# A change to a kernel

A Trainium2 kernel in raw Bass. Each change is traced through the code before it is run; then its result is given, and at the end why.

## The inputs

From the reference program:

~~~python
D_MODEL = 1024
BATCH = 1
SEQ = 256
DEPTH = 2
N_MIXERS = 2
N_CONV_LAYERS = (DEPTH + 1) // 2
N_MLA_LAYERS = DEPTH // 2
N_DENSE_LAYERS = (DEPTH + 1) // 2
N_MOE_LAYERS = DEPTH // 2
CONV_WIDTH = 3
N_HEADS = 8
QK_NOPE_DIM = 128
QK_ROPE_DIM = 64
QK_HEAD_DIM = QK_NOPE_DIM + QK_ROPE_DIM
V_HEAD_DIM = 128
Q_LORA_RANK = 384
KV_LORA_RANK = 256
ROPE_THETA = 10000.0
Q_BLOCK = 128
D_FF_DENSE = 2816
N_EXPERTS = 8
TOP_K = 2
D_FF_EXPERT = 2048
EPS = 1e-6
N_A_LAYERS = (DEPTH + N_MIXERS - 1) // N_MIXERS
N_B_LAYERS = DEPTH // N_MIXERS
ATTN_HEAD_DIM = 128
ATTN_HEADS = D_MODEL // ATTN_HEAD_DIM
MOBA_BLOCK = 256
MOBA_TOPK = 3
Q_CHUNK = 128
SSM_EXPAND = 2
SSM_D_INNER = SSM_EXPAND * D_MODEL
SSM_HEAD_DIM = 64
SSM_HEADS = SSM_D_INNER // SSM_HEAD_DIM
SSM_GROUPS = 8
SSM_HEADS_PER_GROUP = SSM_HEADS // SSM_GROUPS
SSM_STATE = 128
SSM_CONV = 4
SSM_CHUNK = 128
SSM_CONV_DIM = SSM_D_INNER + 2 * SSM_GROUPS * SSM_STATE
D_FF = 2816
_drawn_inputs = setup_inputs
def setup_inputs(seed=0):
    out = dict(first_inputs(seed))
    for name, value in second_inputs(seed + 1).items():
        if name != "x":
            out[name + "_2"] = value
    return out
def setup_inputs(seed=0):
    import zlib
    import numpy as np
    out = dict(_drawn_inputs(seed))
    spreads = {}
    factors = {'mla_q_a_norm': 8.0,
     'mla_kv_a_norm': 5.093,
     'mla_q_norm': 8.0,
     'mla_k_norm': 6.369,
     'attn_q_norm_2': 5.921,
     'attn_k_norm_2': 6.226,
     'ssm_conv_b_2': 3.164,
     'ffn2_norm_2': 5.463,
     'ssm_d_2': 2.784,
     'ssm_norm_2': 10.627}
    for name, (base, spread) in spreads.items():
        noise = np.random.default_rng([zlib.crc32(name.encode()), seed]).standard_normal(out[name].shape)
        drawn = base * np.exp(spread * noise) if base else spread * noise
        out[name] = __import__('jax').numpy.asarray(drawn.astype(out[name].dtype))
    for name, factor in factors.items():
        out[name] = (out[name] * factor).astype(out[name].dtype)
    return out
~~~

## The kernel

This version passes the check below. Parts that the changes do not touch are left out, as marked.

~~~python
import numpy as np
import concourse.bass as bass
from concourse import mybir
from concourse.alu_op_type import AluOpType as ALU
from contextlib import ExitStack
F32 = mybir.dt.float32
F32R = mybir.dt.float32r
I32 = mybir.dt.int32
ACT = mybir.ActivationFunctionType
AX = mybir.AxisListType
P = 128
SEQ = 256
NT = SEQ // P
D = 1024
KT = D // P
# ... lines 16 to 20 left out
EXPERTS = 8
FC = 256
# ... lines 23 to 37 left out
def program(nc, a, out):
    ctx = ExitStack()
    with ctx:
        def sb(name, shape, dt=F32):
            return ctx.enter_context(nc.sbuf_tensor(name, shape, dt))
        def sem(name):
            return ctx.enter_context(nc.semaphore(name))
# ... lines 45 to 52 left out
        actA_hi = sb("actA_hi", [P, KT, SEQ], F32R)
        actA_lo = sb("actA_lo", [P, KT, SEQ], F32R)
        actB_hi = sb("actB_hi", [P, KT, SEQ], F32R)
        actB_lo = sb("actB_lo", [P, KT, SEQ], F32R)
        hT_hi = sb("hT_hi", [P, 2 * SEQ], F32R)
        hT_lo = sb("hT_lo", [P, 2 * SEQ], F32R)
        h_tok = sb("h_tok", [P, NT, FC])
        silu_g = sb("silu_g", [P, NT, FC])
# ... lines 61 to 66 left out
        n_rstd = sb("n_rstd", [P, 10, NT])
# ... lines 68 to 79 left out
        gates = sb("gates", [P, NT, EXPERTS])
# ... lines 81 to 88 left out
        acc = ctx.enter_context(nc.psum_tensor("acc", [P, 4, 512], F32))
        gu = ctx.enter_context(nc.psum_tensor("gu", [P, 2, 512], F32))
        tp = ctx.enter_context(nc.psum_tensor("tp", [P, 2, 512], F32))
        banks6 = [acc[:, 0], acc[:, 1], acc[:, 2], acc[:, 3], gu[:, 0], gu[:, 1]]
# ... lines 93 to 108 left out
        norm_sum = sem("norm_sum")
        norm_rstd = sem("norm_rstd")
        norm_tok = sem("norm_tok")
        tp_full = sem("tp_full")
# ... lines 113 to 118 stand in the diff
        V_FFN1, V_MIX2, V_FFN2 = (0, 61), (0, 77), (0, 93)
        V_SCONV, V_SBIAS, V_SNORM = (1, 0), (2, 0), (2, 32)
        def col(v, n):
            return vecs[:, v[0], v[1] + n:v[1] + n + 1]
# ... lines 123 to 126 left out
        class Stage:
            def __init__(self, kind, kw):
                self.kind = kind
                self.s0, self.u0, self.h0, self.x0, self.c0, self.m = [count[k] for k in (
                    "slab", "tp", "hi", "x", "chunk", "norm")]
                self.gate, self.up, self.down, self.C = kw.get("gate"), kw.get("up"), kw.get("down"), kw.get("C")
                self.scale, self.experts, self.gates = kw.get("scale"), kw.get("experts"), kw.get("gates")
# ... lines 134 to 140 left out
                self.before = self.after = None
        stages = []
        count = dict(slab=0, tp=0, hi=0, x=0, chunk=0, norm=0)
        def stage(kind, slabs=0, tp=0, hi=0, x=0, chunk=0, norm=0, **kw):
            f = Stage(kind, kw)
            for k, n in zip(("slab", "tp", "hi", "x", "chunk", "norm"), (slabs, tp, hi, x, chunk, norm)):
                count[k] += n
            stages.append(f)
        def ffn_stage(gate, up, down, scale, experts=1, gates=None):
            C = gate.shape[-1] // FC
            stage("ffn", slabs=3 * C * experts, tp=C * experts, hi=C * experts, x=2 * experts, chunk=C * experts,
# ... lines 152 to 168 left out
        A, B = (actA_hi, actA_lo), (actB_hi, actB_lo)
# ... lines 170 to 228 left out
        stages_used = stages
        for f, after in zip(stages, stages[1:]):
            if after.kind == "attention":
                f.attention = after
        for before, f, after in zip([None] + stages[:-1], stages, stages[1:] + [None]):
# ... lines 234 to 309 left out
        banks_pair = [acc[:, 0:2, :], acc[:, 2:4, :], gu[:, :, :]]
# ... lines 311 to 315 left out
        def positions(e, f, fn):
# ... lines 317 to 319 left out
            if f.experts > 1:
                with e.Fori(0, f.experts - 1) as ex:
                    for k in range(2, 3 * C + 2):
                        fn(k, 0, ex)
                for k in range(2, 3 * C):
                    fn(k, 0, f.experts - 1)
                return
            trips = (C - 1) // 2 - (f is stages_used[-1])
            with e.Fori(0, trips) as i:
                for k in range(2, 8):
                    fn(k, i, 0)
            for k in range(2 + 6 * trips, 3 * C):
                fn(k, 0, 0)
        def ffn_kind(f, k, ex):
            if k < 2:
                return ("up_a", "up_b")[k], 0
# ... lines 336 to 341 stand in the diff
                    fn(k, ex, first, last, parity)
            body(0, True, False, 0)
            with e.Fori(0, EXPERTS // 2 - 1) as i:
                body(2 * i + 1, False, False, 1)
                body(2 * i + 2, False, False, 0)
            body(EXPERTS - 1, False, True, 1)
# ... lines 348 to 355 left out
        def _(sp):
# ... lines 357 to 360 left out
            def in_cols(w, c0, n, kts):
                kh = (kts[0] + kts[-1] + 1) // 2 if len(kts) > 1 else None
                def halves(slot):
                    v = slot[:, 0:len(kts) * n].rearrange("p (k n) -> p k n", n=n)
                    src = w.rearrange("(k p) n -> p k n", p=P)
                    if kh is None:
                        h = n // 2
                        return [(v[:, :, 0:h], src[:, kts[0]:kts[-1] + 1, c0:c0 + h]),
                                (v[:, :, h:n], src[:, kts[0]:kts[-1] + 1, c0 + h:c0 + n])]
                    a0 = kh - kts[0]
                    cols = slice(c0, c0 + n) if isinstance(c0, int) else bass.ds(c0, n)
# ... lines 372 to 374 left out
            def ffn_loads(f):
                def at(k, i, ex):
# ... lines 377 to 381 left out
                    def halves(slot):
# ... lines 383 to 386 left out
                        k0 = 0 if kind == "up_a" else 4
# ... lines 388 to 396 left out
            for f in stages_used:
                if f.kind == "conv_in":
                    for n in range(12):
                        c0 = (1024, 2048, 0)[n % 3] + 256 * (n // 3)
# ... lines 401 to 434 left out
            for n in range(2):
                cs = slice(512 * n, 512 * (n + 1))
                sp.wait_ge(x_ready, x_total - 1 + n)
                sp.dma_start(out.rearrange("(t p) d -> p t d", p=P)[:, :, cs], x[:, :, cs]).then_inc(out_done, 16)
            sp.wait_ge(out_done, 32)
        @block.gpsimd
        def _(pool):
            def root(f):
# ... lines 443 to 445 left out
                pool.tensor_tensor(n_rstd[:, f.m, :], n_ms[:, f.m, :], n_half[:, 0:NT], ALU.pow).then_inc(norm_rstd, 1)
# ... lines 447 to 476 left out
            for f in stages_used:
                if f.kind == "router":
                    for e in range(EXPERTS):
                        pool.memset(rank8[:, :, e:e + 1], float(EXPERTS - e)).then_inc(rank_ready, 1)
# ... lines 481 to 520 left out
        def _(act):
            def split_hi(base, k, i, per):
# ... lines 523 to 525 left out
                act.activation(whi[:, n0 % SPLIT], raw[:, n0 % RAW], ACT.Copy).then_inc(slab_hi, 1)
# ... lines 527 to 536 left out
            def norm_hi(f, bs):
                v, g0 = f.gain
                for b in bs:
                    act.wait_ge(tp_full, f.u0 + b + 1)
                    for j in range(2):
                        r = act.activation(actA_hi[:, 2 * b + j, :], tp[:, (f.u0 + b) % 2, j * SEQ:(j + 1) * SEQ],
                                           ACT.Copy, scale=col(v, g0 + 2 * b + j))
                    r.then_inc(tp_hi, 1)
            def norm_early(f):
                if f is not None:
                    norm_hi(f, (0, 1))
            def norm_late(f):
                if f is not None:
                    norm_hi(f, (2, 3))
                    squares(f)
            def norm(f):
# ... lines 553 to 557 left out
                    norm_hi(f, (0, 1))
                if not f.late:
                    norm_hi(f, (2, 3))
                    if f.deferred:
# ... lines 562 to 568 stand in the diff
                    kind, c = ffn_kind(f, k, ex)
                    ahead(f.s0, k, i, C // 2 * ex)
                    if k == 0:
                        norm_late(f.before)
# ... lines 573 to 587 stand in the diff
                C = f.C
                v, g0 = V_FFN, KT
                def operand(e, kt, parity):
                    if kt == 0:
                        act.wait_ge(gathered, e + 1)
                    r = act.activation(xg_hi[parity][:, kt * P:(kt + 1) * P],
                                       acc[:, 2 + kt // 4, (kt % 4) * P:(kt % 4 + 1) * P], ACT.Copy, scale=col(v, g0 + kt))
                    if kt % 4 == 3:
                        r.then_inc(xg_hi_done, 1)
                def result(e):
                    act.activation(yg, acc[:, 0:2, :], ACT.Copy).then_inc(yg_done, 1)
                def at(k, ex, first, last, parity):
                    kind, c = ffn_kind(f, k, ex)
                    ahead(f.s0, k, 0, C // 2 * ex)
                    if k == 2 and not first:
                        used(act, f.s0, 1, 0, C // 2 * ex)
# ... lines 604 to 610 stand in the diff
                        bank = tp[:, (f.u0 + t) % 2]
                        if t == 3:
                            act.activation(put, bank[:, 2 * P:4 * P], ACT.Copy)
                        act.activation(hT_hi[:, 0:2 * P], bank[:, 0:2 * P], ACT.Copy).then_inc(tp_hi, 1)
# ... lines 615 to 620 left out
                used(act, f.s0, 3 * C * EXPERTS - 1)
                result(EXPERTS - 1)
# ... lines 623 to 632 left out
            def heads_scaled(f, w, t):
                act.wait_ge(f.sems["qk_root"], w + 1)
                for h in range(HEADS):
                    v = f.mem["qk"][w][:, t, h, 0:QK_NOPE if f.n == 1 and w else f.Dh]
                    r = act.activation(v, v, ACT.Copy, scale=qk_rstd[:, w, t * HEADS + h:t * HEADS + h + 1])
                r.then_inc(f.sems["qk_scaled"], 1)
            def attention(f):
# ... lines 640 to 663 left out
                for h in range(HEADS + 1):
                    if h < HEADS:
                        act.wait_ge(q["head_pT"], h + 1)
                        act.activation(mem["pT"][:, h * 384:(h + 1) * 384], gu[:, h % 2, 0:384],
                                       ACT.Copy).then_inc(q["head_pcopy"], 1)
                    if h:
                        act.wait_ge(q["head_o"], h)
                        act.activation(actB_hi[:, h - 1, :], acc[:, (h - 1) % 4, 0:SEQ], ACT.Copy).then_inc(q["head_ohi"], 1)
            def ssm_in(f):
                def silu_conv(p):
                    act.wait_ge(sx_conv, p + 1)
                    if 2 <= p < 8:
                        act.wait_ge(tp_full, f.u0 + p - 1)
# ... lines 677 to 680 left out
                for n in range(25):
                    ahead(f.s0, n)
                    if n == 0:
# ... lines 684 to 686 left out
                        act.activation(dt_heads, gu[0:SSM_HEADS, 0, 0:SEQ], ACT.Copy).then_inc(dt_copied, 1)
                    elif n <= 16:
# ... lines 689 to 698 left out
                        if p == 1:
                            act.wait_ge(dt_ready, 1)
                            act.activation(dt_exp, dt_abs, ACT.Exp, scale=-1.0).then_inc(dt_e, 1)
                    if n == 17:
# ... lines 703 to 706 left out
                        act.wait_ge(tp_full, f.u0 + 8)
                        act.drain()
                    if n >= 17 and (n - 17) % 2:
                        c = (n - 17) // 2
                        used(act, f.s0, n)
                        act.activation(ssm_z[:, :, 512 * c:512 * (c + 1)], banks_pair[(c + 2) % 3], ACT.Silu).then_inc(sz_silu, 1)
            def ssd(f):
# ... lines 714 to 719 left out
                for n in range(16):
# ... lines 721 to 727 left out
                    act.activation(cb_buf[n % 2], gu[:, 0, 0:P], ACT.Copy).then_inc(sd_cbe, 1)
# ... lines 729 to 734 left out
                    if t == 1:
                        act.wait_ge(sd_y, n)
                        act.activation(state, gu[:, 1, 0:256], ACT.Copy).then_inc(sd_st, 1)
# ... lines 738 to 741 left out
            def ssm_out(f):
                def hi(b):
                    act.wait_ge(tp_full, f.u0 + b + 1)
# ... lines 745 to 748 left out
                    r.then_inc(tp_hi, 1)
# ... lines 750 to 757 left out
            def tables():
# ... lines 759 to 762 left out
                act.activation(router_hi[:, :], router_w[:, :], ACT.Copy).then_inc(router_split, 1)
# ... lines 764 to 775 left out
            for f in stages_used[1:]:
# ... lines 777 to 782 left out
                elif f.kind == "router":
                    act.wait_ge(norm_rstd, f.m)
                    act.wait_ge(router_logits, 1)
                    act.activation(logits_T, acc[0:EXPERTS, 0, 0:SEQ], ACT.Copy).then_inc(router_copied, 1)
# ... lines 787 to 797 left out
                elif f.kind == "mla_down":
                    for n in range(4):
# ... lines 800 to 803 left out
                        if n % 2:
                            c = n // 2
                            used(act, f.s0, n)
                            for t in range(NT):
                                r = act.activation(mla_dn[:, t, 352 * c:352 * (c + 1)], (gu, acc)[c][:, t, 0:352], ACT.Copy,
                                                   scale=n_rstd[:, f.m - 1, t:t + 1])
                            r.then_inc(lat_full, 1)
                    for b in range(3):
                        act.wait_ge(tp_full, f.u0 + b + 1)
# ... lines 813 to 816 left out
                        r.then_inc(tp_hi, 1)
# ... lines 818 to 822 left out
                elif f.kind == "mla_up":
                    for n in range(7):
# ... lines 825 to 833 left out
                        if n < 3:
                            for t in range(NT):
                                r = act.activation(area(1408 + 1536 * t + 512 * n, 512), bank[:, t], ACT.Copy,
                                                   scale=rms[:, t:t + 1])
                        else:
                            for t in range(NT):
                                kv = bank[:, t].rearrange("p (h n) -> p h n", h=2)
                                h0 = 2 * (n - 3)
                                act.activation(mla_qk[1][:, t, h0:h0 + 2, 0:QK_NOPE], kv[:, :, 0:HEAD], ACT.Copy,
                                               scale=rms[:, t:t + 1])
# ... lines 844 to 853 left out
                elif f.kind == "qkv":
                    for n in range(12):
# ... lines 856 to 859 left out
                        if n % 2:
                            c = n // 2
                            used(act, f.s0, n)
                            for t in range(NT):
                                r = act.activation(qkv[:, t, 512 * c:512 * (c + 1)], banks_pair[(c + 2) % 3][:, t], ACT.Copy,
                                                   scale=n_rstd[:, f.m - 1, t:t + 1])
# ... lines 866 to 871 left out
                elif f.kind == "conv_in":
                    for n in range(12):
                        ahead(f.s0, n)
                        g = n // 3
                        if n % 3 == 0:
                            used(act, f.s0, n)
                            act.activation(cT, banks6[n % 3], ACT.Copy).then_inc(conv_c, 1)
                        if n % 3 == 2:
                            act.wait_ge(conv_g, g + 1)
                            act.activation(actB_hi[:, 2 * g:2 * g + 2, :].rearrange("p b n -> p (b n)"), gT,
                                           ACT.Copy).then_inc(conv_hi, 1)
# ... lines 883 to 891 left out
        def _(dve):
# ... lines 893 to 900 left out
            def norm_lo(f, bs):
                v, g0 = f.gain
                for b in bs:
                    dve.wait_ge(tp_hi, f.h0 + b + 1)
                    for j in range(2):
                        r = dve.scalar_tensor_tensor(actA_lo[:, 2 * b + j, :], tp[:, (f.u0 + b) % 2, j * SEQ:(j + 1) * SEQ],
                                                     col(v, g0 + 2 * b + j),
                                                     actA_hi[:, 2 * b + j, :].bitcast(F32), ALU.mult, ALU.subtract)
                    r.then_inc(tp_read, 1)
            def norm_early(f):
                if f is not None:
                    norm_lo(f, (0, 1))
            def norm_late(f):
                if f is not None:
                    norm_lo(f, (2, 3))
            def scaled(f):
                dve.wait_ge(norm_rstd, f.m + 1)
                for t in range(NT):
                    dve.tensor_scalar(hn[:, t], x[:, t], n_rstd[:, f.m, t:t + 1], None, ALU.mult).then_inc(norm_tok, 1)
# ... lines 920 to 926 left out
            def add_half(n, source, scale=1.0):
                for t in range(NT):
                    xs = x[:, t, n * 512:(n + 1) * 512]
                    r = dve.scalar_tensor_tensor(xs, source(t), scale if isinstance(scale, float) else scale(t), xs,
                                                 ALU.mult, ALU.add)
                r.then_inc(x_ready, 1)
            def ffn(f):
                C = f.C
                def t_lo(c, i, ex):
                    dve.wait_ge(tp_hi, f.h0 + c + 1 + 2 * i + C * ex)
                    dve.tensor_tensor(hT_lo[:, :], tp[:, (f.u0 + c) % 2], hT_hi[:, :].bitcast(F32),
                                      ALU.subtract).then_inc(tp_read, 1)
                def at(k, i, ex):
                    kind, c = ffn_kind(f, k, ex)
                    ahead(f.s0, k, i, C // 2 * ex)
                    if k == 0:
                        norm_late(f.before)
# ... lines 944 to 966 stand in the diff
                        used(dve, f.s0, k)
                        add_half(1, lambda t: acc[:, 2 * t + 1], f.scale)
                positions(dve, f, at)
# ... lines 970 to 1000 left out
            def attention(f):
# ... lines 1002 to 1004 left out
                scale = float(f.Dh) ** -0.5
# ... lines 1006 to 1058 left out
            def routed(f):
# ... lines 1060 to 1065 left out
                def at_expert(t, e):
                    return bass.ds(t * EXPERTS + e, 1)
# ... lines 1068 to 1075 left out
                def add(e, t):
                    dve.wait_ge(scattered, 2 * e + 1 + t)
                    dve.scalar_tensor_tensor(x[:, t], acc[:, 2:4, :].rearrange("p b n -> p (b n)"), gates[:, t, bass.ds(e, 1)],
                                             x[:, t], ALU.mult, ALU.add).then_inc(x_ready, 1)
                def at(k, ex, first, last, parity):
                    kind, c = ffn_kind(f, k, ex)
                    ahead(f.s0, k, 0, C // 2 * ex)
# ... lines 1083 to 1090 stand in the diff
                        dve.tensor_tensor(hT_lo[:, 0:2 * P], tp[:, (f.u0 + t) % 2, 0:2 * P], hT_hi[:, 0:2 * P].bitcast(F32),
                                          ALU.subtract).then_inc(tp_read, 1)
                    if not last and k == 12:
# ... lines 1094 to 1101 left out
                for n in range(2):
                    dve.wait_ge(scattered, 2 * EXPERTS - 1 + n)
                    add_half(n, lambda t: acc[:, (2, 0)[n] + t], lambda t: gates[:, t, EXPERTS - 1:])
            def router(f):
                def row(v):
                    return v.unsqueeze(2).broadcast_to([P, NT, EXPERTS])
                dve.wait_ge(router_tokens, 1)
                logits = acc[:, 2, 0:NT * EXPERTS].rearrange("p (t e) -> p t e", t=NT)
# ... lines 1110 to 1112 left out
                for t in range(NT):
                    dve.tensor_scalar(p[:, t, :], logits[:, t, :], n_rstd[:, f.m - 1, t:t + 1], None, ALU.mult)
# ... lines 1115 to 1126 left out
                dve.wait_ge(rank_ready, EXPERTS)
# ... lines 1128 to 1202 left out
            def ssm_in(f):
                def x_tokens(p):
                    dve.wait_ge(tp_full, f.u0 + p + 1)
                    dve.tensor_copy(ssm_x[:, :, 256 * p:256 * (p + 1)], tp[:, (f.u0 + p) % 2].rearrange("p (t n) -> p t n", t=NT)
                                    ).then_inc(tp_read, 1)
                for n in range(25):
                    ahead(f.s0, n)
                    if 1 <= n <= 16:
# ... lines 1211 to 1233 left out
                        if n == 10:
# ... lines 1235 to 1238 left out
                            dve.tensor_tensor(decay0, gu[:, 1, 64:96], neg_cum[:, 0:32], ALU.add).then_inc(cum_neg, 2)
# ... lines 1240 to 1283 left out
            def ssm_out(f):
# ... lines 1285 to 1291 left out
                def lo(b):
                    dve.wait_ge(tp_hi, f.h0 + b + 1)
# ... lines 1294 to 1351 left out
            dve.tensor_copy(vecs[:, :, :].rearrange("p a b -> p (a b)"), gu[:, 1, 0:3 * P]).then_inc(vecs_ready, 1)
# ... lines 1353 to 1355 left out
            for f in stages_used[1:]:
# ... lines 1357 to 1370 left out
                elif f.kind == "mla_down":
# ... lines 1372 to 1375 left out
                    for b in range(3):
                        dve.wait_ge(tp_hi, f.h0 + b + 1)
# ... lines 1378 to 1454 left out
        def _(pe):
            def wait_slab(base, k, i=0, per=0):
                pe.wait_ge(slab_split, base + k + 1 + RAW + RAW * i + RAW * per)
            def three(o, xh, xl, wh, wl, start, stop):
                pe.matmul(o, xh, wh, start=start, stop=False)
                pe.matmul(o, xh, wl, start=False, stop=False)
                return pe.matmul(o, xl, wh, start=False, stop=stop)
# ... lines 1462 to 1481 left out
            def norm_late(f):
                if f is not None:
                    norm_T(f, (2, 3))
# ... lines 1485 to 1489 left out
            def operand_ready(f, kt):
                pe.wait_ge(tp_read, f.u0 - 3 + kt // 2)
            def rows_slab(f, n, aT_hi, aT_lo, kts, width, banks, start, stop, first=False, between=None):
                sl = (f.s0 + n) % SPLIT
                w = [z[:, sl, 0:len(kts) * width].rearrange("p (k n) -> p k n", n=width) for z in (whi, wlo)]
                for j, kt in enumerate(kts):
                    if first:
                        operand_ready(f, kt)
                    if j == 2 and between:
                        between()
                    for t in range(NT):
                        ts = slice(t * P, (t + 1) * P)
                        r = three(banks[t][:, 0:width], aT_hi[:, kt, ts], aT_lo[:, kt, ts], w[0][:, j], w[1][:, j],
                                  start and j == 0, stop and j == len(kts) - 1)
                return r.then_inc(slab_used, 1)
            def cols_slab(f, n, bank, aT_hi, aT_lo, first=False):
                sl = (f.s0 + n) % SPLIT
                w = [z[:, sl].rearrange("p (k n) -> p k n", n=2 * P) for z in (whi, wlo)]
                for b in range(2):
                    bs = slice(b * P, (b + 1) * P)
                    for kt in range(KT):
                        if first and b == 0:
                            operand_ready(f, kt)
                        o = bank[:, b * SEQ:(b + 1) * SEQ]
                        pe.matmul(o, w[0][:, kt, bs], aT_hi[:, kt], start=kt == 0, stop=False)
                        pe.matmul(o, w[0][:, kt, bs], aT_lo[:, kt], start=False, stop=False)
                        r = pe.matmul(o, w[1][:, kt, bs], aT_hi[:, kt], start=False, stop=kt == KT - 1)
                return r.then_inc(slab_used, 1)
# ... lines 1518 to 1524 stand in the diff
                            r = pe.transpose(tp[:, (f.u0 + c) % 2, (2 * j + t) * P:(2 * j + t + 1) * P],
                                             h_tok[:, t, j * P:(j + 1) * P], ident[:, :])
                    r.then_inc(tp_full, 1)
                def at(k, i, ex):
                    kind, c = ffn_kind(f, k, ex)
                    per = C // 2 * ex
                    wait_slab(f.s0, k, i, per)
                    sl = (f.s0 + k) % SPLIT
                    if kind == "down":
                        pe.wait_ge(tp_read, f.u0 + c + 1 + 2 * i + C * ex)
                        w = [z[:, sl].rearrange("p (j n) -> p j n", j=2) for z in (whi, wlo)]
                        last = c == C - 1
                        if f.gates is not None and c == 0:
                            pe.wait_ge(x_ready, f.x0 + 2 * ex)
                        for n in range(2):
                            ns = slice(n * 512, (n + 1) * 512)
# ... lines 1541 to 1546 stand in the diff
                                              w[0][:, j, ns], w[1][:, j, ns],
                                              f.gates is not None and c == 0 and j == 0, last and j == 1)
# ... lines 1549 to 1579 stand in the diff
                mem = f.mem
                pe.wait_ge(q["qk_done"], 4)
                def to_staging(h):
                    for w in range(2):
                        if h:
                            pe.wait_ge((q["head_q"], q["head_k"])[w], h)
                        for n, (d0, dn) in enumerate(f.parts):
                            for t in range(NT):
                                r = pe.transpose(gu[0:dn, w, n * SEQ + t * P:n * SEQ + (t + 1) * P],
# ... lines 1589 to 1602 left out
                def probs(h):
# ... lines 1604 to 1606 left out
                    for b in range(3):
                        r = pe.transpose(gu[:, h % 2, b * P:(b + 1) * P],
# ... lines 1609 to 1629 left out
            def router(f):
                pe.wait_ge(router_done, 1)
                pe.wait_ge(tp_read, f.u0)
# ... lines 1633 to 1638 left out
                for t in range(NT):
                    r = pe.transpose(acc[:, 2, t * EXPERTS:(t + 1) * EXPERTS], logits_T[:, t * P:(t + 1) * P],
                                     ident[0:EXPERTS, 0:EXPERTS])
# ... lines 1642 to 1649 left out
            def routed(f):
# ... lines 1651 to 1660 left out
                def scatter(n, t):
                    pe.wait_ge(yg_done, n + 1)
                    if t:
                        pe.wait_ge(x_ready, f.x0 + 2 * n + 1)
                    for b in range(2):
                        bs = slice(b * 512, (b + 1) * 512)
                        ts = slice(t * P, (t + 1) * P)
# ... lines 1668 to 1674 stand in the diff
                        r = pe.transpose(tp[:, (f.u0 + c) % 2, j * P:(j + 1) * P], h_tok[:, 0, j * P:(j + 1) * P], ident[:, :])
                    if c == 3:
                        for t in range(NT):
                            r = pe.transpose(tp[:, (f.u0 + c) % 2, (2 + t) * P:(3 + t) * P],
                                             pick[:, t * P:(t + 1) * P].bitcast(F32), ident[:, :])
                    r.then_inc(tp_full, 1)
                def at(k, ex, first, last, parity):
# ... lines 1682 to 1684 left out
                    if kind == "up_a" and c % C == 0:
# ... lines 1686 to 1688 left out
                    if kind == "down":
                        pe.wait_ge(tp_read, f.u0 + c + 1 + C * ex)
# ... lines 1691 to 1693 left out
                        for j in range(2):
                            cs = slice(j * P, (j + 1) * P)
                            for n in range(2):
                                ns = slice(n * 512, (n + 1) * 512)
                                r = three(acc[:, n], hT_hi[:, cs], hT_lo[:, cs], w[0][:, j, ns], w[1][:, j, ns],
                                          c == 0 and j == 0, c == C - 1 and j == 1)
                        r.then_inc(slab_used, 1)
                        if k != 3 * C - 1:
                            transposes(c + 1, ex)
                    else:
# ... lines 1704 to 1710 stand in the diff
                                      kind == "up_a" and kt == 0, kind == "up_b" and kt == 3)
                        r.then_inc(slab_used, 1)
                        if k == 1:
                            transposes(0, ex)
# ... lines 1715 to 1723 left out
                pe.wait_ge(yg_done, EXPERTS)
                for n in range(2):
                    ns = slice(n * 512, (n + 1) * 512)
                    for t in range(NT):
# ... lines 1728 to 1733 stand in the diff
                    pe.wait_ge(tp_read, f.u0 + p - 1)
                    for t in range(NT):
                        for b in range(2):
                            r = pe.transpose(tp[:, (f.u0 + p) % 2, (2 * t + b) * P:(2 * t + b + 1) * P],
                                             si_x[p % 2][:, b * SEQ + t * P:b * SEQ + (t + 1) * P], ident[:, :])
                    r.then_inc(tp_full, 1)
                for n in range(25):
                    wait_slab(f.s0, n)
                    if n == 0:
                        w = [z[:, f.s0 % SPLIT, 0:KT * SSM_HEADS] for z in (whi, wlo)]
                        for kt in range(KT):
                            hs = slice(kt * SSM_HEADS, (kt + 1) * SSM_HEADS)
                            operand_ready(f, kt)
                            r = three(gu[0:SSM_HEADS, 0, 0:SEQ], w[0][:, hs], w[1][:, hs], actA_hi[:, kt, :], actA_lo[:, kt, :],
                                      kt == 0, kt == KT - 1)
                        r.then_inc(slab_used, 1)
                    elif n <= 16:
# ... lines 1751 to 1753 left out
                        cols_slab(f, n, banks6[p % 3], *A)
                        if n == 1:
                            pe.wait_ge(dt_copied, 1)
                            for t in range(NT):
                                r = pe.transpose(gu[:, t, 0:SSM_HEADS], dt_heads[:, t * P:(t + 1) * P],
# ... lines 1759 to 1762 left out
                        if n == 8:
# ... lines 1764 to 1767 left out
                            pe.matmul(gu[:, 1, 64:96], ones, a_tok[:, 0:32], start=True, stop=True).then_inc(cum_full, 1)
# ... lines 1769 to 1778 left out
            def ssd(f):
                def first(n):
                    g, t = n // 2, n % 2
                    ts = slice(t * P, (t + 1) * P)
# ... lines 1783 to 1819 left out
            def ssm_out(f):
                def transposes(*bs):
                    for b in bs:
                        u = f.u0 + b
                        pe.wait_ge(sd_tok, b + 1)
                        pe.wait_ge(tp_read, u - 1)
                        for j in range(2):
                            for t in range(NT):
                                r = pe.transpose(tp[:, u % 2, (2 * j + t) * P:(2 * j + t + 1) * P],
                                                 ssm_x[:, t, (2 * b + j) * P:(2 * b + j + 1) * P], ident[:, :])
                        r.then_inc(tp_full, 1)
                transposes(0, 1)
                for n in range(8):
                    wait_slab(f.s0, n)
                    c, q4 = n // 4, n % 4
                    if n < 4:
                        pe.wait_ge(tp_read, f.u0 + 2 * n + 2)
# ... lines 1837 to 1843 left out
            pe.sem_inc(slab_used, SPLIT)
# ... lines 1845 to 1850 left out
            for f in stages_used:
# ... lines 1852 to 1899 left out
                elif f.kind == "mla_up":
                    pe.wait_ge(tp_read, f.u0 - 1)
                    for n in range(7):
                        wait_slab(f.s0, n)
                        if n == 3:
                            pe.wait_ge(tp_read, f.u0)
# ... lines 1906 to 1939 left out
~~~

## The check

Each version is built for the chip and then run in the instruction-level simulator with its race detector on. The run must end, and the outputs must be finite and agree with the reference within bounds. A version can fail by a data race, a semaphore race, a deadlock, NaN or inf, wrong values, a read of memory that it has not written, or a refusal by the build. The simulator fills memory that was never written with NaN and refuses most reads of bytes that still belong to an earlier tile.

## Change 1, to the kernel above

~~~diff
--- before.py
+++ after.py
@@ -113,6 +113,7 @@
         tp_hi = sem("tp_hi")
         tp_read = sem("tp_read")
         gu_silu = sem("gu_silu")
+        gu_half = sem("gu_half")
         gu_read = sem("gu_read")
         out_done = sem("out_done")
         V_MIX, V_FFN, V_CONV, V_QA, V_KVA = (0, 0), (0, 16), (0, 32), (0, 56), (0, 59)
@@ -336,6 +337,8 @@
             if k == 3 * f.C - 1 and isinstance(ex, int) and ex == f.experts - 1:
                 return "down", f.C - 1
             return (("up_a", (k + 1) // 3), ("up_b", k // 3), ("down", (k - 4) // 3))[(k - 2) % 3]
+        def ends_with(f, k, ex):
+            return k == 3 * f.C - 2 and isinstance(ex, int) and ex == f.experts - 1
         def each_expert(e, fn):
             def body(ex, first, last, parity):
                 for k in range(0 if first else 2, 3 * (F_EXPERT // FC) + (0 if last else 2)):
@@ -562,7 +565,7 @@
                         squares(f)
             def ffn(f):
                 C = f.C
-                def t_hi(k, c, i, ex):
+                def t_hi(c, i, ex):
                     act.wait_ge(tp_full, f.u0 + c + 1 + 2 * i + C * ex)
                     act.activation(hT_hi[:, :], tp[:, (f.u0 + c) % 2], ACT.Copy).then_inc(tp_hi, 1)
                 def at(k, i, ex):
@@ -573,15 +576,17 @@
                     if k == 1:
                         act.wait_ge(norm_rstd, f.m)
                     if kind == "up_b":
+                        act.wait_ge(gu_half, f.c0 + c + 1 + 2 * i + C * ex)
+                        act.activation(silu_g[:, 0, :], gu[:, 0, 0:FC], ACT.Silu,
+                                       scale=n_rstd[:, f.m - 1, 0:1]).then_inc(gu_silu, 1)
                         used(act, f.s0, k, i, C // 2 * ex)
-                        for t in range(NT):
-                            r = act.activation(silu_g[:, t, :], gu[:, t, 0:FC], ACT.Silu, scale=n_rstd[:, f.m - 1, t:t + 1])
-                        r.then_inc(gu_silu, 1)
-                        if k == 1:
-                            t_hi(k, 0, 0, ex)
-                    elif kind == "down" and k != 3 * C - 1:
-                        t_hi(k, c + 1, i, ex)
-                    elif kind == "down":
+                        act.activation(silu_g[:, 1, :], gu[:, 1, 0:FC], ACT.Silu,
+                                       scale=n_rstd[:, f.m - 1, 1:2]).then_inc(gu_silu, 1)
+                    elif kind == "up_a" and k:
+                        t_hi(c - 1, i, ex)
+                    elif ends_with(f, k, ex):
+                        t_hi(C - 1, 0, ex)
+                    elif kind == "down" and k == 3 * C - 1:
                         norm_early(f.after)
                 positions(act, f, at)
             def routed(f):
@@ -604,7 +609,7 @@
                         result(ex)
                     if kind == "up_b":
                         used(act, f.s0, k, 0, C // 2 * ex)
-                        act.activation(silu_g[:, 0, :], gu[:, c % 2, 0:FC], ACT.Silu).then_inc(gu_silu, 1)
+                        act.activation(silu_g[:, 0, :], gu[:, c % 2, 0:FC], ACT.Silu).then_inc(gu_silu, 2)
                     t = 0 if k == 1 else c + 1 if kind == "down" and k != 3 * C - 1 else None
                     if t is not None:
                         act.wait_ge(tp_full, f.u0 + t + 1 + C * ex)
@@ -944,23 +949,22 @@
                     if k == 1:
                         dve.wait_ge(norm_rstd, f.m)
                     if kind == "up_b":
-                        dve.wait_ge(gu_silu, f.c0 + c + 1 + 2 * i + C * ex)
                         for t in range(NT):
-                            r = dve.scalar_tensor_tensor(h_tok[:, t, :], gu[:, t, FC:2 * FC], n_rstd[:, f.m - 1, t:t + 1],
-                                                         silu_g[:, t, :], ALU.mult, ALU.mult)
-                        r.then_inc(gu_read, 1)
-                        if k == 1:
-                            t_lo(0, 0, ex)
+                            dve.wait_ge(gu_silu, 2 * (f.c0 + c) + 1 + t + 4 * i + 2 * C * ex)
+                            dve.scalar_tensor_tensor(h_tok[:, t, :], gu[:, t, FC:2 * FC], n_rstd[:, f.m - 1, t:t + 1],
+                                                     silu_g[:, t, :], ALU.mult, ALU.mult).then_inc(gu_read, 1)
                         return
-                    if kind != "down":
+                    if kind == "up_a":
+                        if k:
+                            t_lo(c - 1, i, ex)
                         return
                     if f.gates is not None and c == C - 1:
                         used(dve, f.s0, k, i, C // 2 * ex)
                         for n in range(2):
                             add_half(n, lambda t: acc[:, 2 * t + n], lambda t: f.gates[:, t, bass.ds(ex, 1)])
-                    if k != 3 * C - 1:
-                        t_lo(c + 1, i, ex)
-                    elif f.gates is None:
+                    if ends_with(f, k, ex):
+                        t_lo(C - 1, 0, ex)
+                    elif k == 3 * C - 1 and f.gates is None:
                         dve.wait_ge(acc_half, f.fn + 1)
                         add_half(0, lambda t: acc[:, 2 * t], f.scale)
                         norm_early(f.after)
@@ -1083,8 +1087,8 @@
                     if not first and k in (4, 6):
                         add(ex - 1, k // 5)
                     if kind == "up_b":
-                        dve.wait_ge(gu_silu, f.c0 + c + 1 + C * ex)
-                        dve.tensor_tensor(h_tok[:, 0, :], gu[:, c % 2, FC:2 * FC], silu_g[:, 0, :], ALU.mult).then_inc(gu_read, 1)
+                        dve.wait_ge(gu_silu, 2 * (f.c0 + c + 1) + 2 * C * ex)
+                        dve.tensor_tensor(h_tok[:, 0, :], gu[:, c % 2, FC:2 * FC], silu_g[:, 0, :], ALU.mult).then_inc(gu_read, 2)
                     t = 0 if k == 1 else c + 1 if kind == "down" and k != 3 * C - 1 else None
                     if t is not None:
                         dve.wait_ge(tp_hi, f.h0 + t + 1 + C * ex)
@@ -1518,7 +1522,7 @@
             def ffn(f):
                 C = f.C
                 def transposes(c, i, ex):
-                    pe.wait_ge(gu_read, f.c0 + c + 1 + 2 * i + C * ex)
+                    pe.wait_ge(gu_read, 2 * (f.c0 + c + 1) + 4 * i + 2 * C * ex)
                     pe.wait_ge(tp_read, f.u0 + c - 1 + 2 * i + C * ex)
                     for j in range(2):
                         for t in range(NT):
@@ -1541,6 +1545,8 @@
                             for j in range(2):
                                 if k == 3 * C - 1 and n and j:
                                     norm_early(f.after)
+                                if ends_with(f, k, ex) and n and not j:
+                                    transposes(C - 1, 0, ex)
                                 for t in range(NT):
                                     cs = slice((2 * j + t) * P, (2 * j + t + 1) * P)
                                     r = three(acc[:, 2 * t + n], hT_hi[:, cs], hT_lo[:, cs],
@@ -1549,31 +1555,41 @@
                             if last and n == 0 and f.gates is None:
                                 r.then_inc(acc_half, 1)
                         r.then_inc(slab_used, 1)
-                        if k != 3 * C - 1:
-                            transposes(c + 1, i, ex)
                         return
                     w = [z[:, sl].rearrange("p (k n) -> p k n", k=4) for z in (whi, wlo)]
                     k0 = 0 if kind == "up_a" else 4
-                    if kind == "up_a":
-                        if f.c0 + c > 0:
-                            pe.wait_ge(gu_read, f.c0 + c + 2 * i + C * ex)
-                    for kt in range(4):
-                        if k < 2:
-                            operand_ready(f, k0 + kt)
-                        if k == 0 and kt == 2:
-                            norm_late(f.before)
+                    def up(t, kt):
+                        ts = slice(t * P, (t + 1) * P)
+                        return three(gu[:, t], actA_hi[:, k0 + kt, ts], actA_lo[:, k0 + kt, ts], w[0][:, kt], w[1][:, kt],
+                                     kind == "up_a" and kt == 0, kind == "up_b" and kt == 3)
+                    if k == 0:
+                        if f.c0 > 0:
+                            pe.wait_ge(gu_read, 2 * f.c0)
+                        for kt in range(4):
+                            operand_ready(f, kt)
+                            if kt == 2:
+                                norm_late(f.before)
+                            for t in range(NT):
+                                r = up(t, kt)
+                    else:
                         for t in range(NT):
-                            ts = slice(t * P, (t + 1) * P)
-                            r = three(gu[:, t], actA_hi[:, k0 + kt, ts], actA_lo[:, k0 + kt, ts], w[0][:, kt], w[1][:, kt],
-                                      kind == "up_a" and kt == 0, kind == "up_b" and kt == 3)
+                            if kind == "up_a":
+                                pe.wait_ge(gu_read, 2 * (f.c0 + c) - 1 + t + 4 * i + 2 * C * ex)
+                            for kt in range(4):
+                                if k == 1:
+                                    operand_ready(f, k0 + kt)
+                                r = up(t, kt)
+                            if kind == "up_b" and t == 0:
+                                r.then_inc(gu_half, 1)
                     r.then_inc(slab_used, 1)
+                    if kind == "up_a" and k:
+                        transposes(c - 1, i, ex)
                     if k == 1:
                         if f.gates is None:
                             pe.wait_ge(x_ready, f.x0)
                         for b in range(4 if f.gates is None else 0):
                             pe.matmul(acc[:, b].rearrange("p (a n) -> p a n", a=4), zero_r[:, :],
                                       zero_r[:, :].unsqueeze(1).broadcast_to([P, 4, P]), start=True, stop=False)
-                        transposes(0, 0, ex)
                 positions(pe, f, at)
             def attention(f):
                 q = f.sems
@@ -1668,7 +1684,7 @@
                         r = pe.matmul(acc[:, 2 + b, :], put[:, ts], yg[:, bs], start=True, stop=True)
                     r.then_inc(scattered, 1)
                 def transposes(c, ex):
-                    pe.wait_ge(gu_read, f.c0 + c + 1 + C * ex)
+                    pe.wait_ge(gu_read, 2 * (f.c0 + c + 1) + 2 * C * ex)
                     if f.u0 + c >= 2 or not isinstance(ex, int):
                         pe.wait_ge(tp_read, f.u0 + c - 1 + C * ex)
                     for j in range(2):
@@ -1704,7 +1720,7 @@
                         w = [z[:, sl].rearrange("p (k n) -> p k n", k=4) for z in (whi, wlo)]
                         k0 = 0 if kind == "up_a" else 4
                         if kind == "up_a" and (f.c0 + c >= 2 or not isinstance(ex, int)):
-                            pe.wait_ge(gu_read, f.c0 + c - 1 + C * ex)
+                            pe.wait_ge(gu_read, 2 * (f.c0 + c - 1) + 2 * C * ex)
                         for kt in range(4):
                             ks = slice((k0 + kt) * P, (k0 + kt + 1) * P)
                             r = three(gu[:, c % 2], xg_hi[parity][:, ks], xg_lo[parity][:, ks], w[0][:, kt], w[1][:, kt],
@@ -1728,6 +1744,7 @@
                         ts = slice(t * P, (t + 1) * P)
                         r = pe.matmul(acc[:, (2, 0)[n] + t, :], put[:, ts], yg[:, ns], start=True, stop=True)
                     r.then_inc(scattered, 1)
+                pe.sem_inc(gu_half, C * EXPERTS)
             def ssm_in(f):
                 def x_tokens(p):
                     pe.wait_ge(sx_silu, p + 1)
~~~

### Trace

1. The hunks in order.
 - Semaphores: `gu_half` is added.
 - Helper: `ends_with(f, k, ex)` is true only for the literal `k == 3 * f.C - 2` with the last expert as an int.
 - ACT `ffn`: silu is split by token tile, over `gu` banks 0 and 1 and `silu_g`. It waits `gu_half` for tile 0 and the slab for tile 1, with two `gu_silu` increments. `t_hi` moves to up_a of the next chunk, or to `ends_with`.
 - ACT `routed`: `gu_silu` increments by 2.
 - DVE `ffn`: per-tile waits on `gu_silu`, two `gu_read` increments, and `t_lo` moved as `t_hi` was.
 - DVE `routed`: doubled waits, `gu_read` by 2.
 - PE `ffn`: the `transposes` wait is doubled. The call after down and the one at k 1 go; calls come after up_a (`transposes(c - 1, i, ex)`) and inside down at `ends_with`. The up matmuls run tile by tile, with `gu_half`.
 - PE `routed`: doubled `gu_read` waits, and `pe.sem_inc(gu_half, C * EXPERTS)` at the end.

2. Semaphore scale. A dense chunk adds 2 to `gu_silu` and 2 to `gu_read`. A routed chunk adds 2 by one increment to each. Chunk c at base c0 ends at 2*(c0+c+1). The DVE tile waits are 2(c0+c)+1 and +2, and the loop terms are 4i and 2C*ex. For c=1, i=3 (chunk 7) tile 0 waits 2c0+2+1+12 = 2c0+15, the first increment of chunk 7. This agrees. `gu_half` gets one per dense chunk and 8*8 = 64 for the routed stage, whose C is 2048/256 = 8. That matches the `chunk` count.

3. Can up_a overwrite `gu` too early? For t=0 PE waits 2(c0+c)-1, the first `gu_read` of chunk c-1, made by the DVE instruction reading `gu[:, 0, FC:2 * FC]`. That DVE instruction had waited for the ACT read of the same bank. For t=1 the wait is 2(c0+c). Banks 0 and 1 are separate, so DVE on bank 1 beside PE on bank 0 is no collision. Closed by those waits.

4. Is `h_tok` overwritten under the transposes? They now run after up_a c and read chunk c-1. DVE writes chunk c after `gu_silu`, hence after `gu_half` of up_b c, which PE issues later than `transposes(c-1)`. The Trainium skill's tensor engine page says matmuls start and complete in program order, and a PE transpose is a matmul. Closed by `r.then_inc(gu_half, 1)` sitting on a matmul.

5. Is `hT_hi` safe inside the loop? Order on PE: up_a 1, `transposes(0)`, up_b 1, down 0, up_a 2, `transposes(1)`, up_b 2, down 1. ACT `t_hi(1)` waits `tp_full` of `transposes(1)`, which follows down 0, the last reader of chunk 0. `t_lo(1)` follows `tp_hi`. Closed for every in-loop chunk.

6. Which k values does each engine see? `positions` with experts equal to 1 uses `trips = (C - 1) // 2 - (f is stages_used[-1])`. A dense C is 2816/256 = 11.
 - A stage that is last: trips 4. The loop covers slabs 2 to 25, and the tail is `range(26, 33)`, so literal k = 31 occurs.
 - A stage that is not last: trips 5. The loop emits literal k 2 to 7 for i 0 to 4, slabs 2 to 31. The tail is `range(32, 33)`, only k = 32.
 The end of `Fori` is exclusive: `each_expert` runs body 0, then three trips making 1 to 6, then expert 7.

7. Does `ends_with` ever hold in a stage that is not last? It needs k == 31. Slab 31 is traced as k = 7 with i = 4, and 7 == 31 is false. Hence PE never issues `transposes(10)`, ACT never runs `t_hi(10)`, and DVE never runs `t_lo(10)`.
 Check against moved calls: the last trip has k=2 (up_a, chunk 9) calling `transposes(c-1=0, i=4)`, chunk 8. k=5 (up_a, chunk 10) calls `transposes(1, 4)`, chunk 9. k=7 is down of chunk 9, with no call. k=32 is `"down", f.C - 1`, not up_a and not `ends_with`. The old code made chunk 10's transposes at k=7, i=4 by `transposes(c + 1, i, ex)`, giving 2+8 = 10. That call is removed.

8. What happens at k = 32? PE runs `pe.wait_ge(tp_read, f.u0 + c + 1 + 2 * i + C * ex)` with c=10, i=0, ex=0: u0+11. In this stage DVE has made `t_lo` for chunks 0 to 9, so `tp_read` is u0+10. Could another increment supply the eleventh? At k=32 DVE waits `acc_half`, which PE only increments in the matmuls behind the blocked wait. `norm_early(f.after)` on DVE comes after that wait and needs `tp_hi`. ACT's `norm_early` waits for a `tp_full` from PE's `norm_early`, also behind the blocked wait. PE, DVE and ACT stop for ever.

9. Does such a stage exist? The code has `V_FFN1` and `V_FFN2`, the inputs have a dense layer of width `D_FF_DENSE = 2816` in the first model and further FFNs in the second, and the `(f is stages_used[-1])` term only matters if other FFN stages are not last. The stage list itself is left out, but `norm_early(f.after)` in `ffn` also serves a following stage. A dense FFN before the last stage is well supported.

10. The last stage. At k=31 `transposes(C - 1, 0, ex)` is issued at n=1, j=0, before the down matmuls of that half, which still read `hT_hi[:, cs]` and `hT_lo[:, cs]` of chunk 9. Does anything hold ACT back? `t_hi(C - 1, 0, ex)` waits only `tp_full`, incremented by the transposes, then writes all of `hT_hi`. At most `ahead`, left out, lies before it, and no printed wait names this slab's `slab_used`. That is a probable read/write race on `hT_hi`, but only in a stage reached after the earlier dense ones.

11. The riskier new order elsewhere, `k == 0` with `pe.wait_ge(gu_read, 2 * f.c0)`, closes: all earlier chunks give exactly 2*c0. The `operand_ready` waits for kt 4 to 7 at k == 1 are in the t=0 pass, and again harmlessly at t=1.

12. Weighing. The missing eleventh transpose in a dense stage that is not last is certain on every schedule and met first, since that stage precedes the last one. The `hT_hi` overwrite in the final stage would be a data race but lies beyond the stall. In-loop orders found before the stall all close. The forecast is a hang at PE's `tp_read` wait for u0+11.

Verdict before the run: it deadlocks (chance of passing: 3 in 100).

### Result

The version deadlocked.

~~~text
DeadlockException: Deadlock detected!
simulate(): machine quiescent with 57 timeline(s) still parked — deadlock:
  core 0 I-1142: parked on SemWait { wait: SyncWait { sync_type: semaphore, id: 125, ant_name: Some("norm_sum"), wait_mode: sem_ge_imm, wait_value: Some(6), wait_reg: None }, receive_overhead_ns: 35 }
  core 0 I-1431: parked on SemWait { wait: SyncWait { sync_type: semaphore, id: 128, ant_name: Some("tp_full"), wait_mode: sem_ge_imm, wait_value: Some(20), wait_reg: None }, receive_overhead_ns: 8 }
  core 0 I-216: parked on SemWait { wait: SyncWait { sync_type: semaphore, id: 107, ant_name: Some("slab_split"), wait_mode: sem_ge_imm, wait_value: Some(58), wait_reg: None }, receive_overhead_ns: 0 }
  core 0 I-4091: parked on SemWait { wait: SyncWait { sync_type: semaphore, id: 124, ant_name: Some("acc_half"), wait_mode: sem_ge_imm, wait_value: Some(1), wait_reg: None }, receive_overhead_ns: 7 }
[cut]
~~~

## Trying a fix

Steps 6 to 8 hold: DVE's `acc_half` wait for 1 is the dense stage's k=32, and no eleventh transposes precede it. The cut message omits PE's `tp_read`. Peeling every stage's last trip supplies literal k=31; ACT's slab wait closes step 10's overwrite.

~~~diff
--- before.py
+++ after.py
@@ -326,5 +326,5 @@
                     fn(k, 0, f.experts - 1)
                 return
-            trips = (C - 1) // 2 - (f is stages_used[-1])
+            trips = (C - 1) // 2 - 1
             with e.Fori(0, trips) as i:
                 for k in range(2, 8):
@@ -586,4 +586,5 @@
                         t_hi(c - 1, i, ex)
                     elif ends_with(f, k, ex):
+                        used(act, f.s0, k, i, C // 2 * ex)
                         t_hi(C - 1, 0, ex)
                     elif kind == "down" and k == 3 * C - 1:
~~~

Every dense stage now emits slabs 26 to 32 literally, so PE, ACT and DVE all handle chunk 10 at k=31. ACT overwrites `hT_hi` only after slab 31 is used, and `t_lo` follows through `tp_hi`. PE's remaining matmuls need neither copy, so the wait closes no cycle. Left-out load helpers already serve literals in a last stage. A fault in later stages, hidden by the stall, remains the chief risk. Chance of passing: 82 in 100.

The patched version passed the check.

The pass confirms that the peeled trip ends the stall. The run was not on a chip, and no run tested the ACT wait alone. The patch cures the stall. It also holds ACT's copy of chunk 10 back until slab 31's last matmuls, which still read chunk 9's `hT_hi`, are done. That the load helpers serve the literal slabs was a guess at left-out lines.

## Why change 1 failed

The deciding rule comes from the code: each wait needs its increments, and one chunk's are never emitted. Before the change, `transposes(c + 1, i, ex)` and the `t_hi` and `t_lo` beside it ran in any down slab but the last, so slab 31 traced as k = 7 still served chunk 10. A chip would hang too, since the Trainium skill's page on debugging hangs lists unsatisfiable semaphore waits as a cause.

The trace in hindsight. The forecast was right. Step 7 decided it, and step 8 carried it to the stall.

Step 9 rested on the left-out stage list. The parked waits settle that a dense stage before the last one exists.

Step 10's overwrite of `hT_hi` was not reached by the failing run, and it leaned on the left-out `ahead`. The patched version closes it with a wait for slab 31 on ACT, but no run shows whether the check would have reported a race without that wait.

To carry over. When work is moved to a place recognised by a literal loop index, list the k values that each stage's unrolled tail really emits. A slab traced inside a hardware loop under a smaller k never matches, and its increments vanish on every engine.
